# A change to a kernel

A Trainium2 kernel in raw Bass. Each change is traced through the code before it is run; then its result is given, and at the end why.

## The inputs

From the reference program:

~~~python
D_MODEL = 1024
BATCH = 1
SEQ = 256
DEPTH = 2
GRID_W = 64
CTX_LEN = 256
EPS = 1e-6
D_FF = 2816
LRU_WIDTH = 512
LRU_HEADS = 8
LRU_HEAD_DIM = LRU_WIDTH // LRU_HEADS
CONV_WIDTH = 4
CONV_LEFT = 2
RG_C = 8.0
MLP_GROUPS = 4
MLP_GROUP_DIM = 128
MLP_WIDTH = MLP_GROUPS * MLP_GROUP_DIM
CHUNK = 128
ROWS_PER_CHUNK = CHUNK // GRID_W
MIX_WIDTH = LRU_WIDTH + MLP_WIDTH
IN_PROJ_WIDTH = 2 * LRU_WIDTH + 2 * MLP_WIDTH
N_MOD = 9
kernel_name = "hybrid_rglru_chunkmlp_macaron_dit"
_drawn_inputs = setup_inputs
def setup_inputs(seed: int = 0) -> dict:
    key = jax.random.key(seed)
    ks = jax.random.split(key, 32)
    f32 = jnp.float32
    def nrm(k, shape, s):
        return jax.random.normal(k, shape, f32) * s
    def gain(k, shape):
        return 1.0 + 0.02 * jax.random.normal(k, shape, f32)
    u = jax.random.uniform(ks[20], (DEPTH, 2, LRU_WIDTH), f32, minval=0.9, maxval=0.999)
    a0 = u ** (1.0 / RG_C)
    lru_lambda = jnp.log(a0) - jnp.log1p(-a0)
    return {
        "x": nrm(ks[0], (BATCH, SEQ, D_MODEL), 1.0),
        "c": nrm(ks[1], (BATCH, D_MODEL), 1.0),
        "ctx": nrm(ks[2], (BATCH, CTX_LEN, D_MODEL), 1.0),
        "c_ctx": nrm(ks[3], (D_MODEL,), 1.0),
        "w_ada": nrm(ks[4], (DEPTH, D_MODEL, N_MOD * D_MODEL), 0.5 * D_MODEL ** -0.5),
        "b_ada": nrm(ks[5], (DEPTH, N_MOD * D_MODEL), 0.02),
        "ffn1_norm_g": gain(ks[6], (DEPTH, D_MODEL)),
        "ffn1_w_in": nrm(ks[7], (DEPTH, D_MODEL, 2 * D_FF), D_MODEL ** -0.5),
        "ffn1_w_out": nrm(ks[8], (DEPTH, D_FF, D_MODEL), D_FF ** -0.5),
        "mix_norm_g": gain(ks[9], (DEPTH, D_MODEL)),
        "w_in_mix": nrm(ks[10], (DEPTH, D_MODEL, IN_PROJ_WIDTH), D_MODEL ** -0.5),
        "lru_conv_w": nrm(ks[11], (DEPTH, CONV_WIDTH, LRU_WIDTH), CONV_WIDTH ** -0.5),
        "lru_conv_b": nrm(ks[12], (DEPTH, LRU_WIDTH), 0.02),
        "lru_w_r": nrm(ks[13], (DEPTH, 2, LRU_HEADS, LRU_HEAD_DIM, LRU_HEAD_DIM), LRU_HEAD_DIM ** -0.5),
        "lru_b_r": nrm(ks[14], (DEPTH, 2, LRU_WIDTH), 0.02),
        "lru_w_i": nrm(ks[15], (DEPTH, 2, LRU_HEADS, LRU_HEAD_DIM, LRU_HEAD_DIM), LRU_HEAD_DIM ** -0.5),
        "lru_b_i": nrm(ks[16], (DEPTH, 2, LRU_WIDTH), 0.02),
        "lru_lambda": lru_lambda,
        "sgu_norm_g": gain(ks[17], (DEPTH, MLP_WIDTH)),
        "sgu_w": nrm(ks[18], (DEPTH, MLP_GROUPS, CHUNK, CHUNK), CHUNK ** -0.5),
        "sgu_b": nrm(ks[19], (DEPTH, MLP_GROUPS, CHUNK), 0.02),
        "w_out_mix": nrm(ks[21], (DEPTH, MIX_WIDTH, D_MODEL), MIX_WIDTH ** -0.5),
        "ffn2_norm_g": gain(ks[22], (DEPTH, D_MODEL)),
        "ffn2_w_in": nrm(ks[23], (DEPTH, D_MODEL, 2 * D_FF), D_MODEL ** -0.5),
        "ffn2_w_out": nrm(ks[24], (DEPTH, D_FF, D_MODEL), D_FF ** -0.5),
        "final_norm_g": gain(ks[25], (D_MODEL,)),
    }
def setup_inputs(seed=0):
    import zlib
    import numpy as np
    out = dict(_drawn_inputs(seed))
    spreads = {}
    factors = {'ffn1_norm_g': 8.0,
     'mix_norm_g': 3.915,
     'lru_b_r': 37.353,
     'lru_b_i': 32.555,
     'sgu_norm_g': 8.0,
     'sgu_b': 8.0,
     'ffn2_norm_g': 8.0,
     'final_norm_g': 7.949,
     'lru_conv_b': 3.174}
    for name, (base, spread) in spreads.items():
        noise = np.random.default_rng([zlib.crc32(name.encode()), seed]).standard_normal(out[name].shape)
        drawn = base * np.exp(spread * noise) if base else spread * noise
        out[name] = __import__('jax').numpy.asarray(drawn.astype(out[name].dtype))
    for name, factor in factors.items():
        out[name] = (out[name] * factor).astype(out[name].dtype)
    return out
~~~

## The kernel

This version passes the check below. Parts that the changes do not touch are left out, as marked.

~~~python
from contextlib import ExitStack
import numpy as np
import concourse.bass as bass
from concourse import mybir
F32 = mybir.dt.float32
F32R = mybir.dt.float32r
ACT = mybir.ActivationFunctionType
ALU = mybir.AluOpType
AX_X = mybir.AxisListType.X
P = 128
D = 1024
KD = D // P
SEQ = 256
T = 512
DFF = 2816
KF = DFF // P
DEPTH = 2
LT = 4
# ... lines 19 to 29 left out
             (1, 3), (1, 4), (1, 5), (1, 6), (1, 7), (1, 8)]
assert sorted(ADA_ORDER) == [(l, m) for l in range(DEPTH) for m in range(NMOD)][2:]
UP_MODS = {(0, 0): 4, (0, 1): 4, (1, 0): 4, (1, 1): 0}
# ... lines 33 to 40 stand in the diff
WARM_UP = 2
SUMS_DIRECT = 2
ADA_RING = 2
OUT_PIECES = (slice(0, 1), slice(1, 3), slice(3, 6))
OUT_LAST = slice(6, 8)
# ... lines 46 to 51 left out
C_BR = C_CONV + DEPTH * 5 * LT
C_BI = C_BR + DEPTH * 2 * LT
C_LAM = C_BI + DEPTH * 2 * LT
C_SGU = C_LAM + DEPTH * 2 * LT
N_PAR = C_SGU + DEPTH * LT
def schedule():
    at, slot, mod, ffn, tile = {}, 0, 0, 0, 0
    for l in range(DEPTH):
        for i, part in enumerate(("ffn0", "mix", "ffn1")):
# ... lines 61 to 80 left out
def build(nc, x_t, params, head_w, ada_w, weights, gate_w, sgu_w, sgu_b, out):
    with ExitStack() as ctx:
        def sb(name, shape, dt=F32, scope=ctx):
            return scope.enter_context(nc.sbuf_tensor(name, shape, dt))
        def sem(name):
            return ctx.enter_context(nc.semaphore(name))
        res = sb("res", [P, KD, T])
        with ExitStack() as down_scope:
            down_acc = [sb(f"down_acc{i}", [P, 2, D], F32, down_scope) for i in range(2)]
        with ExitStack() as end_scope:
            final = sb("final", [P, KD, SEQ], F32, end_scope)
        z_hi = sb("z_hi", [P, KD, T], F32R)
        z_lo = sb("z_lo", [P, KD, T], F32R)
        raw = sb("raw", [P, RING, SLOT])
# ... lines 95 to 101 stand in the diff
        mods = sb("mods", [P, DEPTH * NMOD * KD, 2])
        n_gain = sb("n_gain", [P, DEPTH * 3, KD, 2])
        n_shift = sb("n_shift", [P, DEPTH * 3, KD, 2])
        gates = sb("gates", [P, DEPTH * 3, KD, 2])
        par = sb("par", [P, N_PAR])
        c_cols = sb("c_cols", [P, KD, 32])
# ... lines 108 to 114 stand in the diff
        eps = mhalf[:, 4:5]
        bn6 = sb("bn6", [P, 4, 6])
        bn2 = sb("bn2", [P, 4, 2])
        warm = sb("warm", [P, 1])
        base_gain = sb("base_gain", [P, KD])
        with ExitStack() as head_scope:
            ada_head = sb("ada_head", [P, KD, KD * 2 * P], F32, head_scope)
            head_sq = sb("head_sq", [P, KD, T], F32, head_scope)
        with ExitStack() as up_scope:
# ... lines 124 to 127 left out
        with ExitStack() as ffn_scope:
            h_hi = sb("h_hi", [P, KF, T], F32R, ffn_scope)
            h_lo = sb("h_lo", [P, KF, T], F32R, ffn_scope)
        with ExitStack() as y_scope:
            y_hi = sb("y_hi", [P, KD, T], F32R, y_scope)
            y_lo = sb("y_lo", [P, KD, T], F32R, y_scope)
        with ExitStack() as y_scope:
            sb("y_before", [P, 34 * T - 16], F32, y_scope)
            y_hi_alone = sb("y_hi_alone", [P, KD, SEQ], F32R, y_scope)
            y_lo_alone = sb("y_lo_alone", [P, KD, SEQ], F32R, y_scope)
        def over(name):
            with ExitStack() as scope:
# ... lines 140 to 143 left out
        ahead_lo[1] = over("w_lo_row5")
        l_q = sb("l_q", [P, 4, T])
        ahead_hi[2] = over("w_hi_row6")
# ... lines 147 to 170 stand in the diff
        bank = [ctx.enter_context(nc.psum_tensor(f"bank{i}", [P, 512], F32)) for i in range(8)]
        pa, po, p_ada, p_misc = bank[0:4], bank[4:6], bank[6], bank[7]
        x_bank = pa[0:3] + po[1:2]
# ... lines 174 to 177 left out
        raw_in = [sem(f"raw_in{i}") for i in range(RING)]
        ada_in = [sem(f"ada_in{i}") for i in range(ADA_RING)]
        hi_ready, lo_ready, slot_done = sem("hi_ready"), sem("lo_ready"), sem("slot_done")
        acc_first, acc_done, acc_read = sem("acc_first"), sem("acc_done"), sem("acc_read")
        turned, mods_ready = sem("turned"), sem("mods_ready")
        head_in = [sem(f"head_in{i}") for i in range(KD)]
        head_sum, head_mm, head_turned = sem("head_sum"), sem("head_mm"), sem("head_turned")
        x_in = [sem(f"x_in{i}") for i in range(X_PIECES)]
        par_in, out_done, mix_in, bd_in = sem("par_in"), sem("out_done"), sem("mix_in"), sem("bd_in")
        const_ready, cvec_ready = sem("const_ready"), sem("cvec_ready")
        prepped, pool_chain, dve_chain, act_chain = sem("prepped"), sem("pool_chain"), sem("dve_chain"), sem("act_chain")
        silu_ready, hid_ready = sem("silu_ready"), sem("hid_ready")
        hid_hi_ready, hid_lo_ready = sem("hid_hi_ready"), sem("hid_lo_ready")
        res_ready, sq_ready, sqsum_ready = sem("res_ready"), sem("sq_ready"), sem("sqsum_ready")
        lat_done, res_lat_ready, sq_lat_ready = sem("lat_done"), sem("res_lat_ready"), sem("sq_lat_ready")
        total_ready = sem("total_ready")
        ss_done, var_ready, rstd_ready = sem("ss_done"), sem("var_ready"), sem("rstd_ready")
        bcast_done = sem("bcast_done")
        gain_ready, base_gain_ready = sem("gain_ready"), sem("base_gain_ready")
        inverse_ready, again_done = sem("inverse_ready"), sem("again_done")
# ... lines 198 to 210 stand in the diff
        ALONE = (COLS[0], slice(LAT0, LAT0 + SEQ))
        def all_of(n_streams):
            return BOTH if n_streams == 2 else ALONE
        def y_of(l):
            return (y_hi_alone, y_lo_alone, COLS[0]) if l == DEPTH - 1 else (y_hi, y_lo, slice(0, T))
        def y_count(l, k):
            return KD * l + Y_ORDER[l].index(k) + 1
# ... lines 218 to 224 left out
        def gate_banks(l, u):
            return pa[2:4] if l == DEPTH - 1 and u % 2 else [p_ada, p_misc]
# ... lines 227 to 260 left out
        def _(sp):
            def slot_dma(s, r):
                if isinstance(s, int) and s >= SLOTS:
                    return
                if not isinstance(s, int) or s >= RING:
                    sp.wait_ge(lo_ready, s - (RING - 1))
                src = weights[s] if isinstance(s, int) else weights[bass.ds(s, 1)].rearrange("a p n -> p (a n)")
                sp.dma_start(raw[:, r, :], src).then_inc(raw_in[r], 16)
            def piece_dma(at, t):
# ... lines 270 to 274 left out
                if u >= ADA_RING:
                    m, kk = divmod(u - ADA_RING, KD)
                    if kk == 0:
                        sp.wait_ge(acc_first, 2 * m + 2)
                    else:
                        sp.wait_ge(acc_done, acc_count(m, kk, 1))
                sp.dma_start(ada_raw[:, u % ADA_RING, :], ada_w[u]).then_inc(ada_in[u % ADA_RING], 16)
# ... lines 282 to 292 left out
            for i in range(X_PIECES):
                rows = slice(i * KD // X_PIECES, (i + 1) * KD // X_PIECES)
                sp.dma_start(res[:, rows, :], x_t[:, rows, :]).then_inc(x_in[i], 16)
            sp.dma_start(par[:], params).then_inc(par_in, 16)
            for k in range(KD):
                sp.dma_start(ada_head[:, k, :], head_w[k]).then_inc(head_in[k], 16)
# ... lines 299 to 303 left out
            for l in range(DEPTH):
                for f in range(2):
# ... lines 306 to 314 left out
                    for t in range(DOWN_SLOTS):
                        piece_dma(down, t + ADA_RING)
                        slot_dma(down["slot"] + 8 + t, t % RING)
# ... lines 318 to 324 stand in the diff
                        sp.dma_start(bs[:], sgu_b[l].partition_broadcast(P)).then_inc(mix_in, 16)
# ... lines 326 to 333 stand in the diff
                sp.dma_start(out[:, rows, :], final[:, rows, :]).then_inc(out_done, 16)
            for i, rows in enumerate(OUT_PIECES):
                sp.wait_ge(final_ready, i + 1)
                out_dma(rows)
            sp.wait_ge(final_last_ready, 1)
            out_dma(OUT_LAST)
            sp.wait_ge(out_done, 16 * (len(OUT_PIECES) + 1))
        @block.tensor
        def _(pe):
            def product(bank, blk, r, x_hi, x_lo, k, part, start, stop, ahead=None):
                c = slice(blk * P, (blk + 1) * P)
                to, at = part
                high, low = (w_hi[:, r, c], w_lo[:, r, c]) if ahead is None else (ahead_hi[ahead][:, c], ahead_lo[ahead][:, c])
                for i, (w, x) in enumerate(((high, x_hi), (high, x_lo), (low, x_hi))):
                    m = pe.matmul(bank[:, to], w, x[:, k, at], start=start and i == 0,
# ... lines 349 to 566 left out
            def in_stage(l):
# ... lines 568 to 573 left out
                for q in range(SIDE, IN_SLOTS):
                    pe.wait_ge(lo_ready, at["slot"] + q + 1)
                    kind, t = q // 4, q % 4
# ... lines 577 to 582 left out
                    if kind == 1:
                        for kk in range(2):
                            k = 2 * t + kk
                            c = slice(kk * 512, kk * 512 + 512)
                            for m_ in range(wl // P):
                                tk = slice(m_ * P, m_ * P + P)
# ... lines 589 to 591 left out
                    else:
                        dst = {0: x_bank, 2: (po * 2), 3: pa}[kind][t]
                        part = BOTH if kind == 0 or wl == T else LATENT
                        for k in range(KD):
                            m = product(dst, k, q % 4, z_hi, z_lo, k, part, k == 0, k == KD - 1)
                    m.then_inc(slot_done, 1)
                    if GATE_LAG <= q < GATE_LAG + 8:
                        u = q - GATE_LAG
                        t_, d_ = u // 2, u % 2
# ... lines 601 to 622 stand in the diff
                            pe.wait_ge(ti_ready, 8 * (l + 1))
                        else:
                            pe.wait_ge(copy_ready, 8 * l + g + 5)
                        dst = (p_ada, p_misc, po[0], po[1])[g]
                        for m_ in range(wl // P):
                            m = pe.matmul(dst[:, m_ * P:(m_ + 1) * P], v_n[:, m_, g * P:(g + 1) * P], ws[:, g, :],
                                          start=True, stop=True)
                        m.then_inc(spatial_mm, 1)
            def out_stage(l):
# ... lines 632 to 634 left out
                high, low, cols = y_of(l)
                order = Y_ORDER[l]
                def block(d, k):
                    ahead = d - 4 if l == DEPTH - 1 and 4 <= d < 7 else None
                    return product(tail_bank(d, 0, n), k, d % RING, high, low, k, (cols, cols), k == order[0], k == order[-1], ahead)
# ... lines 640 to 722 left out
        def _(act):
            def split_hi(s, r):
# ... lines 725 to 728 left out
                act.activation(w_hi[:, r, :], raw[:, r, :], ACT.Copy).then_inc(hi_ready, 1)
# ... lines 730 to 732 left out
            def square(d, n):
# ... lines 734 to 737 left out
                dst = head_sq[:, d, :] if n == 0 else scr[:, 2 if d == 0 else d % 2, 0:w]
                act.activation(dst, res[:, d, 0:w], ACT.Square).then_inc(sq_ready, 1)
            def square_half(d, n, s):
                if s == 0:
                    act.wait_ge(sqsum_ready, pool_sums(n - 1) + d - 2)
                    act.wait_ge(res_lat_ready, split_before(n) + split_rows(n).index(d) + 1)
# ... lines 744 to 747 left out
            def by_gain(d):
                g = C_GAIN + 3 * DEPTH * KD + d
                act.activation(res[:, d, 0:SEQ], res[:, d, 0:SEQ], ACT.Copy, scale=par[:, g:g + 1]).then_inc(gain_ready, 1)
            def root(n):
                act.wait_ge(ss_done, halves(n) + 1)
                act.activation(tok[:, 0:2], ss_bank(n, 0)[:, 0:2], ACT.Sqrt, bias=eps, scale=1.0 / D).then_inc(var_ready, 1)
            def norm(n, base):
                if n == 3 * DEPTH:
                    root(n)
                    act.wait_ge(again_done, 1)
                    act.activation(inverse, pa[0][:, 0:SEQ], ACT.Copy).then_inc(inverse_ready, 1)
                    return
                def z_high(k, s):
                    act.wait_ge(zt_ready, z_piece(n, k, s))
                    act.activation(z_hi[:, k, row_cols(n, s)], scr[:, k % 3, COLS[s]], ACT.Identity,
                                   bias=n_shift[:, n, k, s:s + 1]).then_inc(z_hi_ready, 1)
                if not split_rows(n):
                    for k, s in pieces(n):
# ... lines 766 to 771 left out
                        if n == 0 and s == 1 and k == 4:
                            act.wait_ge(lam_ready, 1)
                            act.activation(lam_t[:, 1, :], lam_t[:, 0, :], ACT.Exp, scale=-1.0).then_inc(lam_ready, 1)
# ... lines 775 to 800 left out
            def ring_acts(at, t):
                row = ring_piece(at, t)
                if row is not None and row[1] == 0:
# ... lines 804 to 807 left out
                    for st in range(2):
                        act.activation(acc_of(at, mod)[:, st, :], ada_raw[:, 0, :], ACT.Copy,
                                       scale=c_cols[:, 0, st:st + 1]).then_inc(acc_first, 1)
            def up_stage(l, f):
                at = AT[l, "up", f]
                w = dft(3 * l + 2 * f)
                for t in range(UP_SLOTS):
# ... lines 815 to 820 left out
                    else:
                        act.wait_ge(hid_ready, HID0 + 1 + j)
                        act.activation(h_hi[:, jj, all_of(streams(w))[1]], scr[:, 2, 0:w], ACT.Copy).then_inc(hid_hi_ready, 1)
                    ring_acts(at, t)
            def down_stage(l, f):
                at = AT[l, "down", f]
                n = 3 * l + 2 * f + 1
                for q in range(DOWN_SLOTS - (3 if split_rows(n) else 0)):
# ... lines 829 to 835 left out
                        act.activation(warm[:], ones[:, 0:1], ACT.Sqrt)
                    if q % 3 == 2 and n == 3 * DEPTH:
                        act.wait_ge(sq_ready, KD * n + q // 3 + 1)
# ... lines 839 to 849 stand in the diff
                    act.wait_ge(scan_ready, 4 * (DEPTH - 1) + 3)
                act.activation(ahead_hi[i][:], raw[:, i, :], ACT.Copy).then_inc(hi_ready, 1)
            def in_stage(l):
# ... lines 853 to 863 stand in the diff
                    if kind == 0:
                        c = C_CONV + l * 5 * LT + t
                        act.activation(xc[:, t, :], x_bank[t][:], ACT.Identity, bias=par[:, c + 4 * LT:c + 4 * LT + 1],
                                       scale=par[:, c + 2 * LT:c + 2 * LT + 1])
                        if t >= 2:
                            act.wait_ge(xc_ready, 4 * l + t - 1)
                        act.activation(xpad[:, t % 2, :, 2:2 + SEQ], x_bank[t].rearrange("p (s n) -> p s n", s=2),
# ... lines 871 to 881 stand in the diff
                        act.wait_ge(vrstd_ready, l + 1)
                        for m_ in range(wl // P):
                            m = act.activation(v_n[:, m_, :], pa[m_][:], ACT.Identity, bias=tok[:, m_:m_ + 1],
                                               scale=tokr[:, m_:m_ + 1])
                        m.then_inc(vn_ready, 1)
                    late = GATE_LAG + (l == DEPTH - 1)
                    for u in [u_ for u_ in range(8) if q == u_ + (GATE_LAG if u_ < 4 else late)]:
# ... lines 889 to 902 stand in the diff
                        act.activation(l_s[:, r, :], l_q[:, r, :], ACT.Tanh, bias=lam_t[:, 4, c:c + 1],
                                       scale=lam_t[:, 4, c:c + 1]).then_inc(act_chain, 1)
                        if u % 4 == 3:
                            for u_ in range(u - 3, u + 1):
                                act.wait_ge(act_chain, 2 * (8 * l + u_) + 2)
                                act.activation(l_s[:, u_ % 4, :], l_s[:, u_ % 4, :], ACT.Sqrt).then_inc(sqrt_ready, 1)
                    if q == 12:
                        for t_ in range(LT):
                            act.wait_ge(copy_ready, 8 * (l + 1))
                            act.activation(gl[:, t_, 0:wl], gl[:, t_, 0:wl], ACT.Gelu_apprx_tanh).then_inc(gelu_ready, 1)
# ... lines 913 to 915 left out
                    for k in rows.get(q, ()):
# ... lines 917 to 922 left out
                        high, _, cols = y_of(l)
                        act.activation(high[:, k, cols], src[:, k % 4, 0:wl], ACT.Copy).then_inc(y_hi_ready, 1)
# ... lines 925 to 974 left out
        def _(dve):
            chain = [0]
            def link(ins):
                chain[0] += 1
                ins.then_inc(dve_chain, 1)
                dve.wait_ge(dve_chain, chain[0])
            def split_lo(s, r):
# ... lines 982 to 984 left out
                dve.tensor_tensor(w_lo[:, r, :], raw[:, r, :], w_hi[:, r, :].bitcast(F32), ALU.subtract).then_inc(lo_ready, 1)
# ... lines 986 to 1008 left out
            def norm(n, base):
                w = dft(n)
                if n == 0:
                    first = SUMS_DIRECT
                    for d in range(first + 1, KD):
                        dve.wait_ge(sq_ready, d + 1)
                        if d > first + 1:
                            dve.wait_ge(head_sum, d - first - 1)
                        dve.tensor_tensor(scr[:, 2, :], head_sq[:, first, :] if d == first + 1 else scr[:, 2, :], head_sq[:, d, :],
                                          ALU.add).then_inc(head_sum, 1)
                def variance(s):
                    dve.wait_ge(ss_done, halves(n) + s + 1)
                    dve.tensor_scalar(tok[:, 2 * s:2 * s + 2], ss_bank(n, s)[:, 0:2], 1.0 / D, EPS,
                                      ALU.mult, ALU.add).then_inc(var_ready, 1)
# ... lines 1023 to 1052 left out
                if n == 3 * DEPTH:
                    dve.wait_ge(bcast_done, halves(n) + 1)
                    for rows in OUT_PIECES:
                        dve.wait_ge(gain_ready, rows.stop)
                        dve.tensor_tensor(final[:, rows, :], res[:, rows, 0:w],
                                          spread_bank(n, 0)[:, 0:w].unsqueeze(1).to_broadcast([P, rows.stop - rows.start, w]),
                                          ALU.mult).then_inc(final_ready, 1)
                    return
                def scaled(k, s):
# ... lines 1062 to 1065 left out
                    dve.scalar_tensor_tensor(scr[:, k % 3, COLS[s]], res[:, k, COLS[s]], n_gain[:, n, k, s:s + 1],
                                             bank[:, COLS[s]], ALU.mult, ALU.mult).then_inc(zt_ready, 1)
                def z_low(k, s):
                    dve.wait_ge(z_hi_ready, z_piece(n, k, s))
                    dve.scalar_tensor_tensor(z_lo[:, k, row_cols(n, s)], scr[:, k % 3, COLS[s]], n_shift[:, n, k, s:s + 1],
                                             z_hi[:, k, row_cols(n, s)].bitcast(F32), ALU.add, ALU.subtract).then_inc(z_ready, 1)
# ... lines 1072 to 1121 left out
            def ring_adds(at, t):
# ... lines 1123 to 1129 left out
                for st in range(2):
# ... lines 1131 to 1134 left out
                    dve.scalar_tensor_tensor(acc[:, st, :], ada_raw[:, u % ADA_RING, :], c_cols[:, k, st:st + 1],
                                             acc[:, st, :], ALU.mult, ALU.add).then_inc(acc_done, 1)
# ... lines 1137 to 1141 left out
            def up_stage(l, f):
                at = AT[l, "up", f]
                w = dft(3 * l + 2 * f)
                def slot(i, p):
# ... lines 1146 to 1148 left out
                    if q % 2 == 1:
# ... lines 1150 to 1153 left out
                        dve.tensor_tensor(scr[:, 2, 0:w], scr[:, q // 2, 0:w], pa[q][:, 0:w], ALU.mult).then_inc(hid_ready, 1)
                    split_lo(s + 4, q)
                    if q % 2 == 1:
                        dve.wait_ge(hid_hi_ready, j + 1)
                        hid = slice(jj, jj + 1) if isinstance(jj, int) else bass.ds(jj, 1)
                        dve.tensor_tensor(h_lo[:, hid, all_of(streams(w))[1]].rearrange("p a n -> p (a n)"), scr[:, 2, 0:w],
                                          h_hi[:, hid, all_of(streams(w))[1]].rearrange("p a n -> p (a n)").bitcast(F32),
                                          ALU.subtract).then_inc(hid_lo_ready, 1)
# ... lines 1162 to 1179 left out
            def conv(l, t):
                dve.wait_ge(copy_ready, 8 * l + t + 1)
                if t == 0:
                    dve.wait_ge(pad_zero, l + 1)
                o = xc[:, t, :].rearrange("p (s n) -> p s n", s=2)
                c = C_CONV + l * 5 * LT + t
                for k in (0, 1, 3):
                    m = dve.scalar_tensor_tensor(o, xpad[:, t % 2, :, k:k + SEQ], par[:, c + k * LT:c + k * LT + 1], o,
                                                 ALU.mult, ALU.add)
# ... lines 1189 to 1198 stand in the diff
                link(dve.scalar_tensor_tensor(l_bx[:, r, :], l_bx[:, r, :], 1.0, xc[:, u // 2, :], ALU.add, ALU.mult))
                dve.wait_ge(exp_ready, 8 * l + u + 1)
                dve.wait_ge(act_chain, 2 * (8 * l + u) + 2)
                link(dve.scalar_tensor_tensor(l_q[:, r, :], l_a[:, r, :], 1.0, l_bx[:, r, :], ALU.add, ALU.mult))
            def scans(l, t):
                for d in range(2):
# ... lines 1205 to 1207 left out
                    link(dve.scalar_tensor_tensor(l_q[:, r, :], l_q[:, r, :], 0.5, l_s[:, r, :], ALU.mult, ALU.mult))
                    if d == 0:
                        link(dve.tensor_tensor_scan(l_bx[:, r, SEQ:T], l_a[:, r, SEQ:T], l_q[:, r, SEQ:T], 0.0,
                                                    ALU.mult, ALU.add))
                        dve.tensor_tensor_scan(l_bx[:, r, 0:SEQ], l_a[:, r, 0:SEQ], l_q[:, r, 0:SEQ],
                                               l_bx[:, r, T - 1:T], ALU.mult, ALU.add)
                    else:
                        link(dve.tensor_tensor_scan(l_bx[:, r, ::-1], l_a[:, r, ::-1], l_q[:, r, ::-1], 0.0,
                                                    ALU.mult, ALU.add))
                r0 = (2 * t) % 4
                wl = SEQ if l == DEPTH - 1 else T
                dve.tensor_tensor(y_lru[:, t, 0:wl], l_bx[:, r0, 0:wl], l_bx[:, r0 + 1, 0:wl], ALU.add).then_inc(scan_ready, 1)
            def spatial_gate(l, g, wl):
# ... lines 1221 to 1227 left out
                dve.scalar_tensor_tensor(o, src, par[:, c:c + 1], bs[:, g, :].unsqueeze(1).to_broadcast([P, m4, P]),
                                         ALU.mult, ALU.add).then_inc(zz_ready, 1)
            def y_full(l, k, wl):
# ... lines 1231 to 1237 left out
                dve.tensor_tensor(y[:, k % 4, 0:wl], y[:, k % 4, 0:wl], factor, ALU.mult).then_inc(y_ready, 1)
            def y_low(l, k, wl):
                src = y_lru if k < 4 else y_sgu
                high, low, cols = y_of(l)
                dve.wait_ge(y_hi_ready, y_count(l, k))
                dve.tensor_tensor(low[:, k, cols], src[:, k % 4, 0:wl], high[:, k, cols].bitcast(F32),
                                  ALU.subtract).then_inc(y_lo_ready, 1)
            def weight_ahead(slot, i):
                dve.wait_ge(hi_ready, slot + 1)
                dve.tensor_tensor(ahead_lo[i][:], raw[:, i, :], ahead_hi[i][:].bitcast(F32), ALU.subtract).then_inc(lo_ready, 1)
# ... lines 1248 to 1299 left out
                y_low(l, 3, wl)
                weight_ahead(base + 22, 2)
            def in_stage(l):
# ... lines 1303 to 1313 stand in the diff
                        scans(l, q - 7)
                    dve.wait_ge(slot_done, at["slot"] + q + 1)
# ... lines 1316 to 1323 stand in the diff
                        conv(l, q)
                    if q == 7:
                        for m_ in range(m4):
                            m = dve.bn_stats(bn6[:, m_, :], pa[m_][:])
                        link(m)
# ... lines 1329 to 1364 left out
            lam = par[:, C_LAM:C_LAM + DEPTH * 2 * LT]
            def lam_abs():
                dve.wait_ge(par_in, 16)
                link(dve.tensor_scalar(lam_t[:, 0, :], lam, -1.0, None, ALU.mult))
                dve.tensor_tensor(lam_t[:, 0, :], lam_t[:, 0, :], lam, ALU.max).then_inc(lam_ready, 1)
            def softplus():
                dve.wait_ge(lam_ready, 2)
                link(dve.tensor_scalar(lam_t[:, 2, :], lam_t[:, 1, :], 2.0, None, ALU.add))
                link(dve.reciprocal(lam_t[:, 2, :], lam_t[:, 2, :]))
                link(dve.tensor_tensor(lam_t[:, 1, :], lam_t[:, 1, :], lam_t[:, 2, :], ALU.mult))
                link(dve.tensor_tensor(lam_t[:, 2, :], lam_t[:, 1, :], lam_t[:, 1, :], ALU.mult))
                link(dve.tensor_scalar(lam_t[:, 3, :], lam_t[:, 2, :], 1.0 / 17, None, ALU.mult))
                for c in range(15, 1, -2):
                    link(dve.scalar_tensor_tensor(lam_t[:, 3, :], lam_t[:, 3, :], 1.0 / c, lam_t[:, 2, :], ALU.add, ALU.mult))
                link(dve.scalar_tensor_tensor(lam_t[:, 3, :], lam_t[:, 3, :], 1.0, lam_t[:, 1, :], ALU.add, ALU.mult))
                link(dve.tensor_scalar(lam_t[:, 0, :], lam, -1.0, 0.0, ALU.mult, ALU.max))
                link(dve.scalar_tensor_tensor(lam_t[:, 3, :], lam_t[:, 3, :], 2.0, lam_t[:, 0, :], ALU.mult, ALU.add))
# ... lines 1382 to 1388 stand in the diff
            dve.memset(bn6[:], 0.0).then_inc(hid_lo_ready, HID_LO0)
            norm(0, 0)
            for l in range(DEPTH):
# ... lines 1392 to 1398 left out
        def _(pool):
            chain = [0]
            def link(ins):
                chain[0] += 1
                ins.then_inc(pool_chain, 1)
                pool.wait_ge(pool_chain, chain[0])
            def bias_of(l, m):
                c = C_BADA + (l * NMOD + m) * KD
                return par[:, c:c + KD].unsqueeze(2).to_broadcast([P, KD, 2])
            def prep_norm(l, i):
# ... lines 1409 to 1416 left out
                pool.tensor_tensor(n_gain[:, n, :, :], n_gain[:, n, :, :],
                                   par[:, g:g + KD].unsqueeze(2).to_broadcast([P, KD, 2]), ALU.mult).then_inc(prepped, 1)
            def prep_gate(l, i):
# ... lines 1420 to 1424 left out
                pool.tensor_scalar(gates[:, n, :, :], gates[:, n, :, :], 1.0 if i == 1 else 0.5, None,
                                   ALU.mult).then_inc(prepped, 1)
            def norm(n):
# ... lines 1428 to 1433 left out
                if n == 3 * DEPTH:
                    pool.wait_ge(gain_ready, OUT_LAST.stop)
                    pool.wait_ge(inverse_ready, 1)
                    pool.tensor_tensor(final[:, OUT_LAST, :], res[:, OUT_LAST, 0:w],
                                       inverse.unsqueeze(1).to_broadcast([P, OUT_LAST.stop - OUT_LAST.start, w]),
                                       ALU.mult).then_inc(final_last_ready, 1)
# ... lines 1440 to 1444 left out
                for s in range(streams(w) if n < 3 * DEPTH - 1 else 0):
                    m = slice(2 * s, 2 * s + 2)
                    pool.wait_ge(var_ready, halves(n) + s + 1)
                    pool.tensor_tensor(tokr[:, m], tok[:, m], mhalf[:, m], ALU.pow).then_inc(rstd_ready, 1)
            def in_stage(l):
                m4 = (SEQ if l == DEPTH - 1 else T) // P
                pool.wait_ge(vvar_ready, l + 1)
                link(pool.tensor_scalar(tok[:, 0:m4], bn2[:, 0:m4, 1], EPS, None, ALU.add))
                link(pool.tensor_tensor(tokr[:, 0:m4], tok[:, 0:m4], mhalf[:, 0:m4], ALU.pow))
                link(pool.tensor_tensor(tok[:, 0:m4], bn2[:, 0:m4, 0], tokr[:, 0:m4], ALU.mult))
                pool.tensor_scalar(tok[:, 0:m4], tok[:, 0:m4], -1.0, None, ALU.mult).then_inc(vrstd_ready, 1)
            def zero_blocks(l):
# ... lines 1457 to 1466 stand in the diff
            link(pool.memset(ident[:], 0.0))
            for s in range(2):
                pool.memset(sel[:, s, s:s + 1], 1.0)
# ... lines 1470 to 1472 left out
            link(pool.tensor_scalar(base_gain[:], par[:, C_BADA + KD:C_BADA + 2 * KD], 1.0, None, ALU.add))
            pool.tensor_tensor(base_gain[:], base_gain[:], par[:, C_GAIN:C_GAIN + KD], ALU.mult).then_inc(base_gain_ready, 1)
            norm(0)
            for l in range(DEPTH):
                prep_gate(l, 0)
                prep_norm(l, 1)
                norm(3 * l + 1)
                zero_blocks(l)
                prep_gate(l, 1)
                prep_norm(l, 2)
                in_stage(l)
                norm(3 * l + 2)
                prep_gate(l, 2)
# ... lines 1486 to 1488 left out
def _weight_stream(w_in, w_out, w_in_mix, w_out_mix):
# ... lines 1490 to 1493 left out
    for f in range(2):
# ... lines 1495 to 1499 left out
        if f == 0:
            w = LT * P
# ... lines 1502 to 1508 left out
def kernel(**inputs):
# ... lines 1510 to 1525 left out
    gate_w = np.stack([t["lru_w_r"], t["lru_w_i"]], axis=1).reshape(DEPTH, 2, 2, LT, 2, 64, 64)
    gate_w = gate_w.transpose(0, 4, 5, 1, 2, 3, 6).reshape(DEPTH, 2, 64, 16, 64)
# ... lines 1528 to 1538 left out
~~~

## The check

Each version is built for the chip and then run in the instruction-level simulator with its race detector on. The run must end, and the outputs must be finite and agree with the reference within bounds. A version can fail by a data race, a semaphore race, a deadlock, NaN or inf, wrong values, a read of memory that it has not written, or a refusal by the build. The simulator fills memory that was never written with NaN and refuses most reads of bytes that still belong to an earlier tile.

## Change 1, to the kernel above

~~~diff
--- before.py
+++ after.py
@@ -33,8 +33,6 @@
 DOWN_MODS = {(0, 0): 2, (0, 1): 1, (1, 0): 1, (1, 1): 0}
 RING_FROM = 4
 GATE_LAG = 3
-GATE_HIGH_AT = (1, 2, 5, 7)
-GATE_LOW_AT = (0, 1, 5, 7)
 SIDE = 3
 SWEEP_LAG = 2
 X_PIECES = 4
@@ -95,7 +93,7 @@
         w_hi = sb("w_hi", [P, RING, SLOT], F32R)
         w_lo = sb("w_lo", [P, RING, SLOT], F32R)
         ada_raw = sb("ada_raw", [P, ADA_RING, D])
-        bd = ada_raw.rearrange("p r (b c) -> p (r b) c", c=P)
+        bd = ada_raw[:, 0, :].rearrange("p (u c) -> p u c", c=P)
         sel = sb("sel", [P, 2, 32])
         ada_turned = sb("ada_turned", [P, 2 * KD, 32])
         scr = sb("scr", [P, 3, T])
@@ -108,7 +106,7 @@
         ident = sb("ident", [P, P])
         ones = sb("ones", [P, P])
         lam_t = sb("lam_t", [P, 6, DEPTH * 2 * LT])
-        half_b = sb("half_b", [P, 2, DEPTH * 2 * LT])
+        half_b = sb("half_b", [P, 3, DEPTH * 2 * LT])
         tok = sb("tok", [P, 4])
         tokr = sb("tokr", [P, 4])
         mhalf = sb("mhalf", [P, 8])
@@ -147,24 +145,15 @@
         l_bx = sb("l_bx", [P, 4, T])
         ahead_lo[2] = over("w_lo_row6")
         l_a = sb("l_a", [P, 4, T])
-        with ExitStack() as gate_scope:
-            sb("y_lru_first", [P, 2, T], F32, gate_scope)
-            xc_high = sb("xc_high", [P, 2, T], F32R, gate_scope)
         y_lru = sb("y_lru", [P, LT, T])
-        with ExitStack() as gate_scope:
-            sb("gl_first", [P, 2, T], F32, gate_scope)
-            xc_low = sb("xc_low", [P, 2, T], F32R, gate_scope)
         gl = sb("gl", [P, LT, T])
         with ExitStack() as y_scope:
             ahead_hi[0] = sb("w_hi_row4", [P, SLOT], F32R, y_scope)
             ahead_lo[0] = sb("w_lo_row4", [P, SLOT], F32R, y_scope)
         v_n = sb("v_n", [P, 4, 512])
-        with ExitStack() as gate_scope:
-            bd_high = sb("bd_high", [P, 16, P], F32R, gate_scope)
         y_sgu = sb("y_sgu", [P, LT, T])
         xpad = sb("xpad", [P, 2, 2, SEQ + 3])
         xc = sb("xc", [P, LT, T])
-        bd_low = sb("bd_low", [P, 16, P], F32R)
         ws = sb("ws", [P, LT, P])
         bs = sb("bs", [P, LT, P])
         inverse = scr[:, 0, SEQ:T]
@@ -198,13 +187,12 @@
         final_ready, final_last_ready = sem("final_ready"), sem("final_last_ready")
         zt_ready, z_hi_ready, z_ready = sem("zt_ready"), sem("z_hi_ready"), sem("z_ready")
         copy_ready, xc_ready, gate_mm = sem("copy_ready"), sem("xc_ready"), sem("gate_mm")
-        split_hi_ready, split_lo_ready = sem("split_hi_ready"), sem("split_lo_ready")
         ti_ready, exp_ready = sem("ti_ready"), sem("exp_ready")
         sqrt_ready, scan_ready = sem("sqrt_ready"), sem("scan_ready")
         gelu_ready, vvar_ready, vrstd_ready = sem("gelu_ready"), sem("vvar_ready"), sem("vrstd_ready")
         vn_ready, spatial_mm, zz_ready = sem("vn_ready"), sem("spatial_mm"), sem("zz_ready")
         y_ready, y_hi_ready, y_lo_ready = sem("y_ready"), sem("y_hi_ready"), sem("y_lo_ready")
-        lam_ready, bd_zero, pad_zero = sem("lam_ready"), sem("bd_zero"), sem("pad_zero")
+        lam_ready, pad_zero = sem("lam_ready"), sem("pad_zero")
         block = ctx.enter_context(nc.Block())
         COLS = (slice(0, SEQ), slice(SEQ, T))
         LATENT, CONTEXT, BOTH = (COLS[0], COLS[0]), (COLS[1], COLS[1]), (slice(0, T), slice(0, T))
@@ -318,7 +306,10 @@
                         if f == 0 and t == KD * down["mods"]:
                             sp.wait_ge(acc_done, acc_count(down["mod"] + down["mods"] - 1, KD - 1, 1))
                             for a in range(2):
-                                sp.dma_start(bd[64 * a:64 * a + 64, :, 64 * a:64 * a + 64], gate_w[l, a]).then_inc(bd_in, 16)
+                                for kind in range(2):
+                                    c = 64 * (kind ^ a)
+                                    sp.dma_start(bd[64 * a:64 * a + 64, :, c:c + 64],
+                                                 gate_w[l, a][:, 8 * kind:8 * kind + 8, :]).then_inc(bd_in, 16)
                     if f == 0:
                         sp.wait_ge(slot_done, down["slot"] + DOWN_SLOTS)
                         sp.dma_start(ws[:], sgu_w[l]).then_inc(mix_in, 16)
@@ -326,8 +317,6 @@
                         body = stage(AT[l, "in"]["slot"])
                         run(body, IN_SLOTS // 4, 0)
                         sp.wait_ge(slot_done, AT[l, "out"]["slot"])
-                        if l == 0:
-                            sp.wait_ge(split_lo_ready, LT)
                         for i in range(2):
                             body(IN_SLOTS // 4 + i)
             def out_dma(rows):
@@ -601,22 +590,16 @@
                         pe.wait_ge(xc_ready, 4 * l + t_ + 1)
                         if u == 0:
                             pe.wait_ge(mix_in, 32 * (l + 1))
-                            pe.wait_ge(bd_in, 32 * (l + 1))
-                            pe.wait_ge(bd_zero, l + 1)
+                            pe.wait_ge(bd_in, 64 * (l + 1))
                             pe.wait_ge(mods_ready, MODS0 + AT["norm", n]["mod"])
                         if u == 1 and sets == 2:
                             pe.wait_ge(copy_ready, 8 * l + 3)
                         if u >= sets:
                             pe.wait_ge(ti_ready, 8 * l + u - sets + 1)
-                        if l == 0:
-                            pe.wait_ge(split_lo_ready, LT + t_ + 1)
-                        for kind_, dst in enumerate(gate_banks(l, u)):
-                            b = kind_ * 8 + d_ * 4 + t_
-                            if l == 0:
-                                for i, (w, x) in enumerate(((bd_high, xc_high), (bd_high, xc_low), (bd_low, xc_high))):
-                                    m = pe.matmul(dst[:], w[:, b, :], x[:, t_ % 2, :], start=(i == 0), stop=(i == 2))
-                            else:
-                                m = pe.matmul(dst[:], bd[:, b, :], xc[:, t_, :], start=True, stop=True)
+                        for a, dst in enumerate(gate_banks(l, u)):
+                            own = slice(64 * a, 64 * a + 64)
+                            m = pe.matmul(dst[:], bd[own, d_ * 4 + t_, :], xc[own, t_, :], start=True, stop=True,
+                                          tile_position=(64 * a, 0))
                         m.then_inc(gate_mm, 1)
                     for g in {12: (0, 1), 13: (2,), 14: (3,)}.get(q, ()):
                         if g < 2:
@@ -839,11 +822,6 @@
                         by_gain(q // 3)
                     ring_acts(at, q)
                 norm(n, at["slot"] + DOWN_SLOTS)
-            def gate_hi(t):
-                if t >= 2:
-                    act.wait_ge(gate_mm, 2 * (t - 1))
-                act.wait_ge(xc_ready, t + 1)
-                act.activation(xc_high[:, t % 2, :], xc[:, t, :], ACT.Copy).then_inc(split_hi_ready, 1)
             def weight_ahead(slot, i):
                 act.wait_ge(raw_in[i], 16 * (slot // RING + 1))
                 if i > 0:
@@ -853,11 +831,6 @@
                 at = AT[l, "in"]
                 wl = SEQ if l == DEPTH - 1 else T
                 ns = wl // SEQ
-                if l == 0:
-                    act.wait_ge(bd_in, 32)
-                    act.wait_ge(bd_zero, 1)
-                    for t in range(LT):
-                        act.activation(bd_high[:, t::LT, :], bd[:, t::LT, :], ACT.Copy).then_inc(split_hi_ready, 1)
                 for q in range(IN_SLOTS):
                     act.wait_ge(slot_done, at["slot"] + q + 1)
                     kind, t = q // 4, q % 4
@@ -871,11 +844,7 @@
                                        ACT.Copy).then_inc(copy_ready, 1)
                     if kind == 2:
                         act.activation(gl[:, t, 0:wl], po[t % 2][:, 0:wl], ACT.Copy).then_inc(copy_ready, 1)
-                    if l == 0 and q == GATE_HIGH_AT[0]:
-                        gate_hi(0)
                     split_hi(at["slot"] + q + 4, q % 4)
-                    if l == 0 and q in GATE_HIGH_AT[1:]:
-                        gate_hi(GATE_HIGH_AT.index(q))
                     if q == 2:
                         act.activation(warm[:], ones[:, 0:1], ACT.Exp)
                     if q == 9:
@@ -889,14 +858,19 @@
                         t_, d_ = u // 2, u % 2
                         c = l * 8 + d_ * 4 + t_
                         r = u % 4
-                        g_r, g_i = gate_banks(l, u)
+                        first, second = gate_banks(l, u)
+                        low, high = slice(0, 64), slice(64, P)
                         act.wait_ge(gate_mm, 8 * l + u + 1)
                         if u >= 4:
                             act.wait_ge(scan_ready, 4 * l + t_ - 1)
                         elif u == 0:
                             act.wait_ge(lam_ready, 3)
-                        act.activation(l_q[:, r, :], g_r[:], ACT.Tanh, bias=half_b[:, 0, c:c + 1], scale=0.5).then_inc(act_chain, 1)
-                        act.activation(l_bx[:, r, :], g_i[:], ACT.Tanh, bias=half_b[:, 1, c:c + 1], scale=0.5).then_inc(ti_ready, 1)
+                        act.activation(l_q[low, r, :], first[low, :], ACT.Tanh, bias=half_b[low, 0, c:c + 1], scale=0.5)
+                        act.activation(l_q[high, r, :], second[high, :], ACT.Tanh, bias=half_b[high, 0, c:c + 1],
+                                       scale=0.5).then_inc(act_chain, 1)
+                        act.activation(l_bx[low, r, :], first[high, :], ACT.Tanh, bias=half_b[high, 2, c:c + 1], scale=0.5)
+                        act.activation(l_bx[high, r, :], second[low, :], ACT.Tanh, bias=half_b[low, 2, c:c + 1],
+                                       scale=0.5).then_inc(ti_ready, 1)
                         act.wait_ge(act_chain, 2 * (8 * l + u) + 1)
                         act.activation(l_a[:, r, :], l_q[:, r, :], ACT.Exp, bias=lam_t[:, 5, c:c + 1],
                                        scale=lam_t[:, 5, c:c + 1]).then_inc(exp_ready, 1)
@@ -1189,10 +1163,6 @@
                     if k < 3:
                         link(m)
                 m.then_inc(xc_ready, 1)
-            def gate_lo(t):
-                dve.wait_ge(split_hi_ready, LT + t + 1)
-                dve.tensor_tensor(xc_low[:, t % 2, :], xc[:, t, :], xc_high[:, t % 2, :].bitcast(F32),
-                                  ALU.subtract).then_inc(split_lo_ready, 1)
             def coefficients(l, u):
                 r = u % 4
                 dve.wait_ge(ti_ready, 8 * l + u + 1)
@@ -1303,11 +1273,6 @@
                 at = AT[l, "in"]
                 wl = SEQ if l == DEPTH - 1 else T
                 m4 = wl // P
-                if l == 0:
-                    for t in range(LT):
-                        dve.wait_ge(split_hi_ready, t + 1)
-                        dve.tensor_tensor(bd_low[:, t::LT, :], bd[:, t::LT, :], bd_high[:, t::LT, :].bitcast(F32),
-                                          ALU.subtract).then_inc(split_lo_ready, 1)
                 for q in range(12):
                     s = at["slot"] + q + 4
                     if q in (7, 8):
@@ -1316,8 +1281,6 @@
                     if q < 3:
                         conv(l, q)
                     split_lo(s, q % 4)
-                    if l == 0 and q in GATE_LOW_AT:
-                        gate_lo(GATE_LOW_AT.index(q))
                     for u in {3: (0,), 4: (1,), 5: (2,), 6: (3,), 9: (4, 5), 10: (6,), 11: (7,)}.get(q, ()):
                         coefficients(l, u)
                     if q == 3:
@@ -1382,7 +1345,10 @@
                 dve.tensor_scalar(lam_t[:, 4, :], lam_t[:, 3, :], 2.0, None, ALU.mult)
                 dve.tensor_scalar(lam_t[:, 5, :], lam_t[:, 3, :], -4.0, None, ALU.mult)
                 dve.tensor_scalar(half_b[:, 0, :], par[:, C_BR:C_BR + DEPTH * 2 * LT], 0.5, None, ALU.mult)
-                dve.tensor_scalar(half_b[:, 1, :], par[:, C_BI:C_BI + DEPTH * 2 * LT], 0.5, None, ALU.mult).then_inc(lam_ready, 1)
+                for a in range(2):
+                    of, to = slice(64 * a, 64 * a + 64), slice(64 - 64 * a, P - 64 * a)
+                    m = dve.tensor_scalar(half_b[to, 2, :], par[of, C_BI:C_BI + DEPTH * 2 * LT], 0.5, None, ALU.mult)
+                m.then_inc(lam_ready, 1)
             dve.memset(eps, EPS)
             dve.memset(mhalf[:, 0:4], -0.5).then_inc(hid_ready, HID0)
             dve.memset(bn2[:], 0.0).then_inc(res_ready, HID0)
@@ -1457,10 +1423,6 @@
                 pool.wait_ge(slot_done, AT[l, "in"]["slot"])
                 pool.memset(xpad[:, :, :, 0:2], 0.0)
                 pool.memset(xpad[:, :, :, 2 + SEQ:3 + SEQ], 0.0).then_inc(pad_zero, 1)
-                pool.wait_ge(pad_zero, l + 1)
-                link(pool.memset(bd[0:64, :, 64:P], 0.0))
-                pool.memset(bd[64:P, :, 0:64], 0.0).then_inc(bd_zero, 1)
-                pool.wait_ge(bd_zero, l + 1)
             pool.memset(c_cols[:], 0.0)
             pool.memset(ones[:], 1.0)
             pool.memset(sel[:], 0.0)
~~~

### Trace

1. The hunks, in order.
 - Constants GATE_HIGH_AT and GATE_LOW_AT go.
 - `bd` becomes a view of `ada_raw[:, 0, :]`, shape [128, 8, 128].
 - `half_b` grows from 2 to 3 rows of 16 floats (+64 B per partition).
 - `xc_high`, `xc_low`, `bd_high` (scoped overlays) and `bd_low` (unscoped, [P,16,P], 8 KiB) go.
 - Semaphores `split_hi_ready`, `split_lo_ready`, `bd_zero` go.
 - SP issues four gate DMAs per layer instead of two; its wait on `split_lo_ready` goes.
 - PE does two K=64 fp32 matmuls per u, with `tile_position`.
 - ACT loses `gate_hi` and the `bd_high` copies, and reads gates with four half-height Tanh.
 - DVE loses `gate_lo` and the `bd_low` subtractions, and writes `half_b` row 2 crosswise.
 - Pool loses the zeroing of `bd`.

2. Gate weight layout. `gate_w` ends as [DEPTH, a, 64, 16, 64] with index kind*8 + d*4 + t. The DMA puts `8 * kind:8 * kind + 8` at `c = 64 * (kind ^ a)`. For a=0, r sits in columns 0:64 and i in 64:128; for a=1, i sits in 0:64 and r in 64:128. All 128 rows and 128 columns of the 8 blocks are covered, so no zeroing is needed. PE index `d_ * 4 + t_` runs 0..7, inside 8.

3. Gate read. `first` holds r of head 0 in partitions 0:64 and i of head 0 in 64:128; `second` holds i of head 1 low and r of head 1 high. `l_q[low]` from `first[low]` and `l_q[high]` from `second[high]` are both r. `l_bx[low]` from `first[high]` and `l_bx[high]` from `second[low]` are both i. The bias for `l_bx[low]` is `half_b[high, 2]`; the a=0 trip has of=0:64, to=64:128, so that holds head 0's b_i. The a=1 trip gives low from par[64:128]. Values match. Row 1 of `half_b` is never written, but its only printed reader is replaced.

4. Is a partition-shifted ACT or DVE operand legal? Each operand takes its own start partition, 0 or 64, with 64 rows. In each Tanh the PSUM input and the bias start at the same partition. Nothing printed objects.

5. PE row tiles. Operand rows 0:64 and 64:128 match positions (0,0) and (64,0). Two row tiles may run at once, and the Trainium skill's PSUM page forbids different row tiles in one bank at the same time; here they go to two different banks from `gate_banks`. The TensorE page says matmuls complete in program order, so `gate_mm` on the second covers the first. Both are single matmuls with start=True, so no accumulation crosses them.

6. Semaphore counts. Four DMAs × 16 = 64; PE waits 64 for l=0 and 128 for l=1, both full totals. ACT's waits on `bd_in` 32 and `bd_zero` vanish together with the reads. `act_chain` still rises once per Tanh group and once per second Tanh: 2*(8l+u)+1 and +2 remain right. `ti_ready` rises on the fourth Tanh; ACT is strict FIFO, so the earlier three reads of the banks precede it.

7. Lifetime of `bd`. The gate DMAs still follow `sp.wait_ge(acc_done, ...)`. Reuse of ring slot 0 after the in stage follows `sp.wait_ge(slot_done, AT[l, "out"]["slot"])`; u=7 is issued by PE at q=10, before the later in slots' increments. The removed `split_lo_ready` wait protected reads that no longer exist.

8. `xc` is now read by PE in layer 0 too. PE waits `xc_ready` 4l+t_+1; layer 1 rewrites `xc` after later `slot_done` counts. Layer 1 already used this pacing. Closed.

9. Removed allocations: do addresses shift? The overlays sit in ExitStack scopes that are popped, so the following tensors keep their places. `bd_low` is unscoped: it occupied 16*128 = 2048 floats = 4T between `xc` and `ws`. Without it `ws` and `bs` slide down 4T. `half_b` shifts everything after it equally, which cancels.

10. Does anything address that area by a fixed offset? Yes: `sb("y_before", [P, 34 * T - 16], F32, y_scope)` precedes `y_hi_alone` and `y_lo_alone`, each KD*SEQ = 2048 floats = 4T. From the common base, `y_hi_alone` is [34T-16, 38T-16) and `y_lo_alone` is [38T-16, 42T-16).

11. The other side, from the same base. Printed: l_q, l_bx, l_a, y_lru, gl, v_n, y_sgu at 4T each = 28T; xpad 2*2*259 = 1036 = 2T+12 floats; xc 4T. `l_s` is also used with four rows of T, and its allocation is not among the printed ones, so it belongs to the omitted lines just before `ahead_lo[1]`. With it, the four l_ buffers fill 16T, exactly the size of `y_hi` plus `y_lo`, which must leave `y_lru` intact. Then xpad starts at 32T, xc at about 34T+12, and xc ends at about 38T+12.

12. Before the change: bd_low [38T+12, 42T+12), ws from 42T+12. `y_lo_alone` ended at 42T-16, just under `ws`, lying on xc's tail and on `bd_low`, dead in layer 1. After: ws is [38T+12, 39T+12) and bs [39T+12, 40T+12). `y_lo_alone` rows k=0,1 cover [38T-16, 39T-16), nearly all of `ws`; k=2,3 cover nearly all of `bs`; k=4 begins at 40T-16 and takes the last 28 floats of `bs`. A few floats of alignment padding do not change this.

13. Are `ws` and `bs` dead when layer 1 writes there? `y_of(1)` selects the alone buffers, and `y_low` writes `low[:, k, cols]`. PE reads `ws[:, g, :]` at q=12 (g 0,1), 13 and 14; DVE reads `bs[:, g, :]` in `spatial_gate`. `y_low(l, k)` waits only for `y_hi_ready`. For k<4 that chain leads to `scan_ready` and gelu, which ACT does at q=12 for all four tiles, before PE reaches g=2 and g=3. Nothing printed in the y_low chain waits for `spatial_mm`.

14. The order of DVE calls and Y_ORDER are left out. If every `spatial_gate` precedes every `y_low`, the overlap with `ws` is harmless. The printed ACT `rows.get(q, ())` spreads y rows over in slots, which suggests y rows mix with the spatial slots. A `y_low` of k 0 or 1 ahead of the DVE wait for the last spatial matmul leaves a DVE write to `ws` unordered with a PE read. A `y_low` of k 2, 3 or 4 ahead of the last `spatial_gate` overwrites part of `bs` in DVE order, perhaps giving wrong values only.

15. Weighing. The gate arithmetic, counts and bank use hold. The open fault is the fixed offset 34T-16, which leaned on `bd_low` and now puts `y_lo_alone` over live `ws` and `bs`. It rests on the inferred place of `l_s` and on omitted call order. The expected first sign is a data race between PE reading `ws` and DVE writing `y_lo_alone` in layer 1, with wrong values as the nearest alternative.

Verdict before the run: it fails with a data race (chance of passing: 30 in 100).

### Result

The version failed with a data race.

~~~text
RaceCondition: Single-core race (core 0)
WRITE(y_lo_alone) without proper synchronization with prior op READ(ws) which is PE instruction #6650, but this WRITE is only synchronized with PE instructions through #6648.
Prior Instruction I-8380 :  PE Matmult out=[dt.float32@bank4_set+128:[[512, 128], [1, 128]]] in=[dt.float32@ws_set+256:[[512, 128], [1, 128]], dt.float32@v_n_set+768:[[2048, 128], [1, 128]]] start_tensor_calc=True stop_tensor_calc=True tile_size=(128, 128) tile_position=(0, 0)  update:S[spatial_mm]++1
Current Instruction I-13745 : DVE TensorTensor wait:S[y_hi_ready]>=10 out=[dt.float32r@y_lo_alone_set+256:[[2048, 128], [1, 256]]] in=[dt.float32@y_lru_set+512:[[2048, 128], [1, 256]], dt.float32@y_hi_alone_set+256:[[2048, 128], [1, 256]]] op=AluOpType.subtract  update:S[y_lo_ready]++1
~~~

## Trying a fix

Steps 12 to 14 found it: DVE's `y_lo_alone` row 1 (+256) overwrites `ws` group 2 (+256), which PE #6650 reads; DVE is ordered only through #6648. A spacer of 4T-28 floats puts `ws` past `y_lo_alone`; moving `y_before` down 4T would hit live `y_sgu`.

~~~diff
--- before.py
+++ after.py
@@ -155,4 +155,5 @@
         xpad = sb("xpad", [P, 2, 2, SEQ + 3])
         xc = sb("xc", [P, LT, T])
+        sb("y_lo_room", [P, 4 * T - 28])
         ws = sb("ws", [P, LT, P])
         bs = sb("bs", [P, LT, P])
~~~

By the trace's offsets `xc` ends at 38T+12 or, padded, a few floats later, so `ws` starts at 42T-16 or above, where `y_lo_alone` ends. `bs` then ends near 44T, about the end of `h_lo`, so the space total should hold. The base rests on left-out lines, and the simulator may still object to values or to the new gate reads in layer 1. Passing is likely. Chance of passing: 87 in 100.

The patched version passed the check.

The run confirms that parting `ws` from `y_lo_alone` cures the race with the gate rewrite kept; the patched version was not run on a chip. No wait is added. It gives up most of the 8 KiB per partition that deleting `bd_low` freed: 2020 of 2048 floats. The try's offsets, and its reason against moving `y_before`, rest on the left-out `l_s`; the pass does not prove them. No other printed place needs mending.

## Why change 1 failed

The message carries the rule that decides: a write must be ordered after an earlier read of the same bytes. Before the change no semaphore kept these two accesses apart; the 4T floats of `bd_low`, unused by layer 1, kept `ws` and `bs` clear of `y_lo_alone`.

A chip is exposed too: the addresses really coincide, and the Trainium skill's architecture overview calls unsynced concurrent access to the same memory a real hazard.

The trace in hindsight. Steps 9 to 12 decided it: the fixed offset against the removed `bd_low`.

Step 14 is false, "giving wrong values only": on the trace's offsets row k=2 starts at 39T-16 and `ws` ends at 39T+12, so it also overwrites 28 floats of g=3 in `ws`; and after k=3 or 4 the last `spatial_gate` would read bytes of `bs` that were written through `y_lo_alone`, a read the simulator can refuse. The step is also too wide for k=0, which it ties to the last spatial matmul: that row ends at 38.5T-16, inside g=1, so a wait for g=1's matmul would already order it.

Step 13's "before PE reaches g=2 and g=3" is unproved: ACT's q=12 work follows `slot_done`, and no printed line orders it against PE's q=13 matmul.

Step 11 guessed where `l_s` stands; step 14 rested on the left-out `Y_ORDER` and call order. The message settles that the two buffers overlap, and that k=1 comes second in layer 1.

The feared damage to `bs` shares the cause; the patched version, with `ws` and `bs` back above the end of `y_lo_alone`, lacks it.

To carry over. When a change deletes, resizes or moves an unscoped buffer, recompute every overlay placed by a literal pad such as `34 * T - 16` against the buffers whose addresses shift, and check what orders the accesses of any that now overlap.
